# A change to a kernel

A Trainium2 kernel in raw Bass. Each change is traced through the code before it is run; then its result is given, and at the end why.

## The inputs

From the reference program:

~~~python
D_MODEL = 1024
BATCH = 1
SEQ = 256
DEPTH = 2
ATTN_WIDTH = D_MODEL // 2
HEAD_DIM = 64
N_ATTN_HEADS = ATTN_WIDTH // HEAD_DIM
DILATED_PATTERNS = ((128, 1), (512, 4), (2048, 16))
REL_BUCKETS = 32
REL_MAX_DISTANCE = 1024
SSM_WIDTH = D_MODEL - ATTN_WIDTH
SSM_GROUP = 16
SSM_GROUPS = SSM_WIDTH // SSM_GROUP
SSM_STATE = 64
STEP_MIN = 1e-3
STEP_MAX = 1e-1
PEER_HEADS = 8
PEER_KEYS = 128
PEER_EXPERTS = PEER_KEYS * PEER_KEYS
PEER_QUERY_DIM = 128
PEER_TOPK = 16
PEER_CHUNK = 128
EPS = 1e-6
NEG_INF = -1e30
kernel_name = "hybrid_dilated_attn_s5_peer_encoder"
_drawn_inputs = setup_inputs
def setup_inputs(seed: int = 0) -> dict:
    key = jax.random.key(seed)
    ks = jax.random.split(key, 24)
    f32 = jnp.float32
    def nrm(k, shape, scale):
        return jax.random.normal(k, shape, f32) * scale
    mix_in = 3 * ATTN_WIDTH + SSM_WIDTH
    ssm_shape = (DEPTH, 2, SSM_GROUPS, SSM_STATE)
    return {
        "x": nrm(ks[0], (BATCH, SEQ, D_MODEL), 1.0),
        "w_in": nrm(ks[1], (DEPTH, D_MODEL, mix_in), D_MODEL ** -0.5),
        "w_out": nrm(ks[2], (DEPTH, D_MODEL, D_MODEL), D_MODEL ** -0.5),
        "rel_bias": nrm(ks[3], (REL_BUCKETS, N_ATTN_HEADS), 0.5),
        "g_attn": 1.0 + nrm(ks[4], (DEPTH, ATTN_WIDTH), 0.05),
        "g_ssm": 1.0 + nrm(ks[5], (DEPTH, SSM_WIDTH), 0.05),
        "norm_mix": 1.0 + nrm(ks[6], (DEPTH, D_MODEL), 0.05),
        "norm_ffn": 1.0 + nrm(ks[7], (DEPTH, D_MODEL), 0.05),
        "lam_re": -0.5 + nrm(ks[8], ssm_shape, 0.01),
        "lam_im": math.pi * jnp.arange(SSM_STATE, dtype=f32) + nrm(ks[9], ssm_shape, 0.01),
        "log_step": jax.random.uniform(ks[10], (DEPTH, 2, SSM_GROUPS), f32,
                                       minval=math.log(STEP_MIN), maxval=math.log(STEP_MAX)),
        "b_re": nrm(ks[11], (DEPTH, 2, SSM_GROUPS, SSM_STATE, SSM_GROUP), (2 * SSM_GROUP) ** -0.5),
        "b_im": nrm(ks[12], (DEPTH, 2, SSM_GROUPS, SSM_STATE, SSM_GROUP), (2 * SSM_GROUP) ** -0.5),
        "c_re": nrm(ks[13], (DEPTH, 2, SSM_GROUPS, SSM_GROUP, SSM_STATE), (2 * SSM_STATE) ** -0.5),
        "c_im": nrm(ks[14], (DEPTH, 2, SSM_GROUPS, SSM_GROUP, SSM_STATE), (2 * SSM_STATE) ** -0.5),
        "d_skip": nrm(ks[15], (DEPTH, SSM_WIDTH), 1.0),
        "w_glu": nrm(ks[16], (DEPTH, SSM_WIDTH, 2 * SSM_WIDTH), SSM_WIDTH ** -0.5),
        "w_query": nrm(ks[17], (DEPTH, D_MODEL, PEER_HEADS * PEER_QUERY_DIM), D_MODEL ** -0.5),
        "sub_keys": nrm(ks[18], (DEPTH, 2, PEER_HEADS, PEER_KEYS, PEER_QUERY_DIM // 2),
                         (PEER_QUERY_DIM // 2) ** -0.5),
        "expert_u": nrm(ks[19], (DEPTH, PEER_EXPERTS, D_MODEL), D_MODEL ** -0.5),
        "expert_v": nrm(ks[20], (DEPTH, PEER_EXPERTS, D_MODEL), PEER_HEADS ** -0.5),
        "norm_final": 1.0 + nrm(ks[21], (D_MODEL,), 0.05),
    }
def setup_inputs(seed=0):
    import zlib
    import numpy as np
    out = dict(_drawn_inputs(seed))
    spreads = {}
    factors = {}
    for name, (base, spread) in spreads.items():
        noise = np.random.default_rng([zlib.crc32(name.encode()), seed]).standard_normal(out[name].shape)
        drawn = base * np.exp(spread * noise) if base else spread * noise
        out[name] = __import__('jax').numpy.asarray(drawn.astype(out[name].dtype))
    for name, factor in factors.items():
        out[name] = (out[name] * factor).astype(out[name].dtype)
    return out
~~~

## The kernel

This version passes the check below. Parts that the changes do not touch are left out, as marked.

~~~python
import concourse.bass as bass
from concourse import mybir
from contextlib import ExitStack
F32 = mybir.dt.float32
F32R = mybir.dt.float32r
U32 = mybir.dt.uint32
ALU = mybir.AluOpType
ACT = mybir.ActivationFunctionType
AX = mybir.AxisListType
P = 128
D = 1024
S = 256
DEPTH = 2
AW = 512
HD = 64
NH = 8
NQ = 4
DC = D // P
TT = S // P
NT = 8
PAIRS = NT // 2
PH = 8
PK = 128
TOPK = 16
EPS = 1e-6
ROUND = 12582912.0
GRID14 = 768.0
TWO_PI_A = 6.28125
TWO_PI_B = 0.0019353071795864769
INV_TWO_PI = 0.15915494309189535
TWO_PI_BELOW = 6.28318501
HALF_PI = 1.5707963267948966
LOWEST = -3.0e38
NCONST = 3 * P + 32
TOEP = 2 * S
HEAD_UPS = 6
EARLY = HEAD_UPS * PH
AHEAD = 8
# ... lines 39 to 49 left out
def encoder(nc, x, w_in, w_out, w_glu, w_query, keys, expert_u, expert_v, rel_bias, gains,
            norm_final, ssm_par, ssm_b, ssm_c, consts, bucket_rows, out):
    ctx = ExitStack()
    with ctx:
# ... lines 54 to 57 left out
        cst = sb("cst", [P, NCONST])
        ident, antiident, iota = cst[:, 0:P], cst[:, P:2 * P], cst[:, 2 * P:3 * P]
        steps_ab = cst[:, 3 * P:3 * P + 32]
        iota16 = cst[:, 2 * P:2 * P + TOPK]
# ... lines 62 to 64 left out
        eps_c, half_pi_c, one_c = tiny[:, 0:1], tiny[:, 1:2], tiny[:, 2:3]
# ... lines 66 to 73 left out
        v_raw_all = sb("v_raw", [P, 2 * D])
        v_raw = [v_raw_all[:, i * D:(i + 1) * D] for i in range(2)]
        u_all = v_raw_all[:, :].rearrange("p (q r t) -> p q r t", q=NQ, r=2)
        act_w = sb("act_w", [P, 2, S])
        c_more = sb("c_more", [P, 3, NT, 32])
        hot1 = [v_raw[b // 2][:, b % 2 * HOT * PK:(b % 2 + 1) * HOT * PK].rearrange("p (j n) -> p j n", j=HOT)
# ... lines 80 to 85 left out
        early_raw = [u_raw[i][:, :, :].rearrange("p k n -> p (k n)") for i in range(2)] + v_raw
        arena = sb("arena", [P, PK * S])
        gates = arena[:, :].rearrange("p (c t) -> p c t", t=S)
        at = [0]
        def take(words):
            at[0] += words
            assert at[0] <= PK * S
# ... lines 93 to 98 stand in the diff
        slots = take(4 * S)
        c_raw = slots[:, 0:NT * 2 * 32].rearrange("p (n r m) -> p n r m", n=NT, r=2)
# ... lines 101 to 107 stand in the diff
        big = at[0]
        tab = take(2 * NT * S).rearrange("p (s n t) -> p s n t", s=2, n=NT)
        turn_f = take(2 * 2 * S)
        turn = turn_f.rearrange("p (s r t) -> p s r t", s=2, r=2)
        turn2 = take(2 * 2 * S).rearrange("p (s r t) -> p s r t", s=2, r=2)
        drive = take(2 * 2 * S).rearrange("p (s r t) -> p s r t", s=2, r=2)
        state = take(2 * 2 * S).rearrange("p (s r t) -> p s r t", s=2, r=2)
        outc_a = take(2 * 2 * S).rearrange("p (s r t) -> p s r t", s=2, r=2)
        outs_a = take(2 * 2 * S).rearrange("p (s r t) -> p s r t", s=2, r=2)
# ... lines 117 to 122 left out
        b_f = take(NT * 2 * P)
        b_sb = b_f.rearrange("p (n r m) -> p n r m", n=NT, r=2)
        mixT = b_f.rearrange("p (k t) -> p k t", k=DC)
        c_sb0 = take(3 * NT * 32).rearrange("p (j n m) -> p j n m", j=3, n=NT)
# ... lines 127 to 139 stand in the diff
        hT = hT_f.rearrange("p (k t) -> p k t", k=DC)
        mixn = hT_f.rearrange("p (a n) -> p a n", a=TT)
        wq_slot = b_f.rearrange("p (s k n) -> p s k n", s=2, k=DC)
        at[0] = big + DC * D + TT * D + NT * 2 * P
        assert big + DC * D + TT * D >= EARLY * S
        key_slot = take(2 * P).rearrange("p (s n) -> p s n", s=2)
        def again(words):
            return take(words)
# ... lines 148 to 165 left out
        assert at[0] <= stat_end - 32
# ... lines 167 to 177 left out
        s_const = sem("s_const")
        s_memset = sem("s_memset")
# ... lines 180 to 186 left out
        s_par = sem("s_par")
# ... lines 188 to 194 left out
        s_p1 = sem("s_p1")
        s_p2 = sem("s_p2")
        s_p3 = sem("s_p3")
# ... lines 198 to 269 left out
        s_wt = sem("s_wt")
# ... lines 271 to 274 left out
        block = ctx.enter_context(nc.Block())
        def col(ap, i, n=1):
            return ap[:, bass.ds(i, n)]
        def over(ap, n):
# ... lines 279 to 287 stand in the diff
            overlap = bass.AP(toep_d, 0, [[1, P], [TOEP, NH], [1, 3 * P]])
            def load_u(l, c, s):
                sp.dma_start(u_raw[s][:, :, :], expert_u[bass.ds(l * PK + c, 1), :, :]
                             .rearrange("o p n -> (o p) n").rearrange("p (k n) -> p k n", k=DC)).then_inc(s_u_ld[s], 16)
            def load_v(l, c, dst, signal):
                sp.dma_start(dst, expert_v[bass.ds(l * PK + c, 1), :, :]
                             .rearrange("o p n -> (o p) n")).then_inc(signal, 16)
            def load_w(it, kind, n, signal):
                sp.dma_start(w_slot[:, kind:kind + n, :, :],
                             w_in[bass.ds(it, 1), :, kind * D:(kind + n) * D].rearrange("o p n -> (o p) n")
                             .rearrange("p (m k n) -> p m k n", m=n, k=DC)).then_inc(signal, 16)
            def load_c(it):
                sp.dma_start(c_raw, ssm_c[bass.ds(it, 1), :, :].rearrange("o p n -> (o p) n")
                             .rearrange("p (n r m) -> p n r m", n=NT, r=2)).then_inc(s_c_ld, 16)
            def load_b(it, half):
                sp.wait_ge(s_bu, NT * it + 4 + 4 * half)
                n = NT * P
                sp.dma_start(b_f[:, half * n:(half + 1) * n],
                             ssm_b[bass.ds(it, 1), :, half * n:(half + 1) * n].rearrange("o p n -> (o p) n"))\
                    .then_inc(s_b_ld[half], 16)
            def first_load(l, part):
                if part == 0:
                    load_w(l * NQ, 3, 1, s_w_u)
                elif part == 1:
                    load_w(l * NQ, 0, 2, s_w_qk)
                elif part == 2:
                    load_w(l * NQ, 2, 1, s_w_v)
                    load_c(l * NQ)
                else:
                    sp.dma_start(gain[:, :], gains[bass.ds(l, 1), :, :].rearrange("o p n -> (o p) n"))\
# ... lines 318 to 327 stand in the diff
                    sp.wait_ge(s_proj, 3 * it + 4)
                    load_w(it + 1, 3, 1, s_w_u)
                    load_b(it, 1)
# ... lines 331 to 340 left out
                sp.dma_start(w_glu_sb, w_glu[bass.ds(l, 1), :, :].rearrange("o p n -> (o p) n")
                             .rearrange("p (k n) -> p k n", k=4)).then_inc(s_wglu, 16)
                sp.wait_ge(s_y, 4 + (l + 1) * NT * NQ)
                sp.dma_start(w_out_sb, w_out[bass.ds(l, 1), :, :].rearrange("o p n -> (o p) n")
                             .rearrange("p (k n) -> p k n", k=DC)).then_inc(s_wout, 16)
                def first_u(k):
                    sp.dma_start(early_raw[k], expert_u[bass.ds(l * PK + k, 1), :, :]
# ... lines 348 to 353 left out
                def load_head(h, s):
                    ih = l * PH + h
                    sp.dma_start(wq_slot[:, s, :, :], w_query[bass.ds(ih, 1), :, :]
                                 .rearrange("o p n -> (o p) n").rearrange("p (k n) -> p k n", k=DC))\
                        .then_inc(s_wq[s], 16)
                    sp.dma_start(key_slot[:, s, :], keys[bass.ds(ih, 1), :, :]
# ... lines 360 to 363 left out
                def next_v(c, s):
                    sp.wait_ge(s_v_lo, l * PK + c - 1)
                    load_v(l, c, v_raw[s], s_v_ld[s])
                def early_v(c, k):
                    load_v(l, c, early_raw[k], s_vu_ld[k] if k < 2 else s_v_ld[k - 2])
                def early_u(c, k):
                    sp.dma_start(early_raw[k], expert_u[bass.ds(l * PK + c, 1), :, :]
# ... lines 371 to 381 left out
                with sp.Fori(0, PH // 2 - 1) as hp:
# ... lines 383 to 386 left out
                for c in range(EARLY, EARLY + AHEAD):
                    sp.wait_ge(s_u_lo, l * PK + c - (3 if c < EARLY + 2 else 1))
                    load_u(l, c, c % 2)
                for s in range(2):
                    sp.wait_ge(s_u_lo, l * PK + EARLY + AHEAD - 1 + s)
# ... lines 392 to 395 left out
                with sp.Fori(0, EARLY // 4 - 1) as i:
                    for k in range(4):
                        sp.wait_ge(s_v_lo, l * PK + i * 4 + k + 1)
                        early_v(i * 4 + k + 4, k)
                for s in range(2):
                    sp.wait_ge(s_v_lo, l * PK + EARLY - 3 + s)
# ... lines 402 to 407 stand in the diff
                    if j == 0:
                        sp.wait_ge(s_wt, l * PK + FIRST_READ)
                        sp.dma_start(xs_f, x_d.ap()).then_inc(s_xback, 16)
                    elif more and j < 5:
                        first_load(l + 1, j - 1)
                with sp.Fori(0, (PK - EARLY - AHEAD - 10) // 2) as i:
                    for s in range(2):
                        next_v(i * 2 + s + EARLY + 10, s)
                        next_u(i * 2 + s + EARLY + AHEAD + 10, s)
                for c in range(PK - AHEAD, PK):
                    next_v(c, c % 2)
            for part in range(4):
                first_load(0, part)
            with sp.Fori(0, DEPTH - 1) as l:
# ... lines 422 to 429 left out
        def _(pe):
            pe.wait_ge(s_const, 16)
# ... lines 432 to 441 left out
            with pe.Fori(0, DEPTH) as l:
# ... lines 443 to 469 left out
                def b_pair(q, p):
# ... lines 471 to 475 left out
                    pe.wait_ge(s_pp, it * NT + 2 * p + 2)
# ... lines 477 to 483 left out
                def c_pair(q, p):
# ... lines 485 to 488 left out
                    pe.wait_ge(s_outc, 2 + it * NT + 2 * p + 2)
                    pe.wait_ge(s_outs, 2 + it * NT + 2 * p + 2)
                    for j, (kind, part) in enumerate(((0, 0), (1, 1), (2, 0), (2, 1))):
                        for n in (2 * p, 2 * p + 1):
                            k, o = n % 4, n // 4 * S
                            src = (outc, outs, outs, outc)[j][n % 4]
                            m = pe.matmul(ps[32 * k:32 * k + 32, 7, o:o + S], c_sb[q % 2][:, kind, n, :],
                                          src[:, part, :], start=(j == 0), stop=(j == 3))
                            if j == 3:
                                m.then_inc(s_y, 1)
                def scores(q, head):
# ... lines 500 to 502 left out
                    for a in range(TT):
                        dst = ps[:, SCORE_BANK[head], a * S:(a + 1) * S]
                        pe.matmul(dst, antiident, bias[:, bass.ds(q * 2 + head, 1), P - a * P:P - a * P + S]
# ... lines 506 to 531 left out
                def attention(q, s, late):
                    if (s, late) == (0, True):
# ... lines 534 to 536 left out
                    if (s, late) == (1, False):
                        scores(q, 1)
                    if (s, late) == (2, False):
                        prob_transposes(q, 0)
                    if (s, late) == (2, True):
# ... lines 542 to 575 left out
                for a in range(TT):
                    for half in range(2):
                        for k in range(4):
                            m = pe.matmul(ps[:, 2 * a + half, :], yT[:, k, a * P:(a + 1) * P],
                                          w_glu_sb[:, k, half * AW:(half + 1) * AW],
# ... lines 581 to 617 left out
                def down(c, s, first=False, last=False):
                    n = l * PK + c
                    pe.wait_ge(s_v_lo, n + 1)
                    pe.wait_ge(s_wt, n + 1)
                    terms = ((0, 0), (0, 1), (1, 0))
                    for a in range(TT):
                        for j, (wp, vp) in enumerate(terms):
                            for half in range(2):
                                m = pe.matmul(ps[:, 2 * a + half, :], w_hl[s][:, wp, a * P:(a + 1) * P],
                                              v_hl[s][:, vp, half * 512:(half + 1) * 512],
                                              start=(first and j == 0), stop=(last and j == 2))
# ... lines 629 to 656 left out
                with pe.Fori(0, PH // 2 - 1) as hp:
# ... lines 658 to 672 left out
                for t in range(N_BATCH):
# ... lines 674 to 681 left out
                    if t % GAP_AHEAD == GAP_AHEAD - 3 and ahead < AHEAD:
# ... lines 683 to 686 left out
                assert ahead == AHEAD
                down(0, 0, first=True)
                down(1, 1)
                with pe.Fori(0, EARLY // 2 - 1) as i:
                    for s in range(2):
                        down(i * 2 + s + 2, s)
                with pe.Fori(0, (PK - EARLY) // 8 - 1) as i:
                    for j in range(8):
# ... lines 695 to 698 left out
                        up_ahead(c + AHEAD, j, early_hl[j % 2])
                for c in range(PK - AHEAD, PK):
                    down(c, c % 2, last=(c == PK - 1))
        @block.scalar
        def _(act):
            AHEAD_BANK = (6, 6, 7, 7, 4, 4, 5, 5)
            AHEAD_HALF = (0, 1, 0, 1, 0, 1, 0, 1)
            def fenced(func=ACT.Copy):
                act.activation(fence[0:1, 0:1], fence[0:1, 1:2], func)
# ... lines 708 to 718 stand in the diff
                table_of(ACT.Sqrt)
                act.wait_ge(s_layer, 1 + l)
                for a in range(TT):
                    act.wait_ge(s_xin, 16 * (a + 1))
                    squares(xs[:, a, :], D, a, turn_f)
# ... lines 724 to 738 stand in the diff
                    act.activation(tab[:, 1, tiles, :], tab[:, 0, tiles, :], ACT.Abs)
                    act.drain()
                    act.activation(tab[:, 0, tiles, :], tab[:, 0, tiles, :], ACT.Sin, scale=TWO_PI_BELOW)
                    act.activation(tab[:, 1, tiles, :], tab[:, 1, tiles, :], ACT.Sin, scale=-TWO_PI_BELOW,
                                   bias=half_pi_c).then_inc(s_tab, 1)
# ... lines 744 to 750 left out
                def copy_qk(q):
                    act.wait_ge(s_proj, 3 + 3 * (l * NQ + q) + 2)
                    act.activation(qT, ps[:, 0, 0:S], ACT.Copy, scale=HD ** -0.5)
# ... lines 754 to 759 left out
                def copy_c(q):
                    it = l * NQ + q
                    act.wait_ge(s_c_tmp, 1 + it + 1)
                    if q >= 2:
                        act.wait_ge(s_y, 4 + (it - 1) * NT)
                    act.activation(c_sb[q % 2][:, 0, :, :], c_tmp[:, 0, :, :], ACT.Copy)
                    act.activation(c_sb[q % 2][:, 1, :, :], c_tmp[:, 0, :, :], ACT.Copy, scale=-1.0)
                    act.activation(c_sb[q % 2][:, 2, :, :], c_tmp[:, 2, :, :], ACT.Copy).then_inc(s_c, 1)
                def exps(q, head):
                    act.wait_ge(s_max, (l * NQ + q) * 2 + head + 1)
                    for a in range(TT):
                        s = 2 * head + a
                        m = act.activation(probs[:, s, :], ps[:, SCORE_BANK[head], a * S:(a + 1) * S], ACT.Exp,
                                           bias=stat[:, 8 + s:9 + s], accum_out=stat[:, 12 + s:13 + s])
# ... lines 774 to 776 left out
                    act.activation(pT, ps[:, SCORE_BANK[head], :].rearrange("p (s a n) -> p s a n", s=2, a=TT), ACT.Copy)\
                        .then_inc(s_pT, 1)
                def gelu_y(q):
                    act.drain()
# ... lines 781 to 790 stand in the diff
                for q in range(NQ):
                    more = q + 1 < NQ
                    angles(q * PAIRS + 3)
                    if q:
                        gelu_y(q - 1)
                    if more:
# ... lines 797 to 799 left out
                    if more:
                        angles(q * PAIRS + 4)
                    copy_probs(q, 0)
                    if more:
                        angles(q * PAIRS + 5)
                        copy_qk(q + 1)
                    copy_probs(q, 1)
                    if more:
                        copy_c(q + 1)
                        angles(q * PAIRS + 6)
# ... lines 810 to 812 left out
                for a in range(TT):
                    squares(attn[:, a, :], AW, 16 + 2 * a, probs_f[:, a * AW:(a + 1) * AW])
                for a in range(TT):
                    act.wait_ge(s_glu, l * TT + a + 1)
                    act.activation(ssm[:, a, :], ps[:, 2 * a + 1, :], ACT.Sigmoid).then_inc(s_sig, 1)
                    table_of(ACT.Sqrt)
                    act.drain()
                    act.wait_ge(s_ssm, l * TT + a + 1)
                    squares(ssm[:, a, :], AW, 17 + 2 * a, probs_f[:, a * AW:(a + 1) * AW])
                    act.drain()
                    act.activation(stat[:, 20 + 2 * a:22 + 2 * a], stat[:, 16 + 2 * a:18 + 2 * a], ACT.Sqrt,
                                   bias=eps_c, scale=1.0 / AW).then_inc(s_rms, 1)
# ... lines 825 to 844 left out
                table_of(ACT.Sqrt)
                for a in range(TT):
                    act.wait_ge(s_x1, TT * l + a + 1)
                    squares(xs[:, a, :], D, a, probs_f)
                    act.drain()
                    act.activation(stat[:, 2 + a:3 + a], stat[:, a:a + 1], ACT.Sqrt, bias=eps_c,
                                   scale=1.0 / D).then_inc(s_rms, 1)
# ... lines 852 to 858 left out
                def gelu_early(c, s):
# ... lines 860 to 862 left out
                    act.activation(gates[:, bass.ds(c, 1), :].rearrange("p o t -> p (o t)"), ps[:, 4 + s, 0:S],
                                   ACT.Gelu).then_inc(s_gelu, 1)
                def gelu(c, j):
# ... lines 866 to 868 left out
                    act.wait_ge(s_wt, n - 1)
# ... lines 870 to 880 left out
                def head(h, s, following, nth, last=False):
                    for j in range(HEAD_UPS):
                        c, k = h * HEAD_UPS + j, s * HEAD_UPS + j
                        if not last or j < HEAD_UPS - 3:
# ... lines 885 to 896 left out
                with act.Fori(0, PH // 2 - 1) as hp:
# ... lines 898 to 900 left out
                head(PH - 1, 1, False, 3 * PH // 2 - 3, last=True)
                act.wait_ge(s_topd, l + 1)
                act.activation(sel[:, 2, :, :, :], sel[:, 2, :, :, :], ACT.Exp).then_inc(s_gexp, 1)
# ... lines 904 to 909 left out
                def hot_second(t):
# ... lines 911 to 913 left out
                    for j in range(HOT):
                        o = t * HOT + j
                        act.activation(apart[:, j, :], iota, ACT.Square, scale=-1.0, bias=sel_T[:, 1, o:o + 1])
                    act.drain()
                    act.activation(hot2[t % 3], apart[:, :, :], ACT.Relu, scale=-1.0, bias=one_c)\
# ... lines 919 to 931 left out
                act.wait_ge(s_u_mm, 2 + l * PK + EARLY + AHEAD)
                with act.Fori(0, EARLY // 4) as i:
# ... lines 934 to 938 left out
                def late(i, j, ups):
                    c = i * 8 + j + EARLY
                    if j % 2 == 0:
                        gelu(c, j)
                        gelu(c + 1, j + 1)
                    high_v(c, j % 2, v_raw[j % 2], s_v_ld[j % 2], l * V_LD + EARLY_LD + i * 4 + j // 2 + 1)
# ... lines 945 to 953 stand in the diff
            act.wait_ge(s_layer, 1 + DEPTH)
            for a in range(TT):
                if a:
# ... lines 957 to 959 left out
            act.activation(stat[:, 2:4], stat[:, 0:2], ACT.Sqrt, bias=eps_c, scale=1.0 / D).then_inc(s_rms, 1)
        @block.vector
        def _(dve):
# ... lines 963 to 966 left out
            dve.memset(half_pi_c, HALF_PI).then_inc(s_memset, 1)
# ... lines 968 to 974 left out
            dve.sem_inc(s_bu, NT)
            for counter in (s_layer, s_c, s_c_tmp, s_qk_sb, s_v_sb, s_attn, s_pT, s_pv, s_ysum, s_yT,
                            s_ptr, s_sc, s_sc_sb, s_sc_used):
# ... lines 978 to 983 stand in the diff
                    dve.reciprocal(stat[:, 4 + a:5 + a], stat[:, 2 + a:3 + a])
                    dve.drain()
                    dve.tensor_scalar(xn[:, a, :], xs[:, a, :], stat[:, 4 + a:5 + a], None, ALU.mult)\
                        .then_inc(s_xn, 1)
                def gained(dst, a, g, transposed, count, done):
                    for j in range(2):
                        dve.wait_ge(transposed, count + 2 * a + j + 1)
                        tt(dst[:, 4 * j:4 * j + 4, a * P:(a + 1) * P],
                           ps[:, 2 * a + j, :].rearrange("p (c t) -> p c t", c=4),
                           g[:, 4 * j:4 * j + 4].unsqueeze(2).broadcast_to([P, 4, P]), ALU.mult).then_inc(done, 1)
                for a in range(TT):
                    normed(a, 6 * l + a + 1)
# ... lines 996 to 1037 stand in the diff
                    some = angle[:, q * NT + 2 * p:q * NT + 2 * p + 2, :]
                    shape = [P, 2, 16, 16]
                    a_part = some[:, :, 0:16].unsqueeze(3).broadcast_to(shape)
                    b_part = some[:, :, 16:32].unsqueeze(2).broadcast_to(shape)
                    dve.drain()
                    if q:
                        done = 2 + l * NQ * NT + 2 * (g - PAIRS + 1)
                        dve.wait_ge(s_outc, done)
                        dve.wait_ge(s_outs, done)
                    tt(tab[:, 0, tiles, :].rearrange("p n (a b) -> p n a b", a=16), a_part, b_part, ALU.add)
                    dve.drain()
                    dve.tensor_scalar(tab[:, 1, tiles, :], tab[:, 0, tiles, :], ROUND, ROUND, ALU.add, ALU.subtract)
                    dve.drain()
                    tt(tab[:, 0, tiles, :], tab[:, 0, tiles, :], tab[:, 1, tiles, :], ALU.subtract)\
                        .then_inc(s_turns, 1)
                def two(j, n):
                    return over(tab[:, j, n % NT, :], 2)
                def turn_in(q, n):
                    s, it = n % 2, l * NQ + q
                    if s == 0:
                        dve.wait_ge(s_tab, it * PAIRS + n // 2 + 1)
                    dve.wait_ge(s_bu, NT + it * NT + n + 1)
                    dve.wait_ge(s_drive, it * NT + n + 1)
                    src = ps[:, 5 + s, :].rearrange("p (r t) -> p r t", r=2)
                    tt(turn[:, s, :, :], src, two(1, n), ALU.mult)
                    tt(turn2[:, s, :, :], src, two(0, n), ALU.mult).then_inc(s_pp, 1)
                def scan(q, n):
                    s, it = n % 2, l * NQ + q
                    dve.wait_ge(s_drive, 2 + it * NT + n + 1)
                    dve.wait_ge(s_outc, it * NT + n + 1)
                    dve.wait_ge(s_outs, it * NT + n + 1)
                    r_all = ps[:, MAG_BANK, q * NT + n:q * NT + n + 1].broadcast_to([P, S])
                    for r in range(2):
                        dve.tensor_tensor_scan(state[:, s, r, :], r_all, drive[:, s, r, :], 0.0,
                                               ALU.mult, ALU.add).then_inc(s_state, 1)
# ... lines 1073 to 1077 left out
                def attn_out(q):
# ... lines 1079 to 1081 left out
                    for s in range(4):
                        m = dve.tensor_scalar(attn[:, s % 2, (q * 2 + s // 2) * HD:(q * 2 + s // 2 + 1) * HD],
# ... lines 1084 to 1086 left out
                def y_sum(q):
                    it = l * NQ + q
                    dve.wait_ge(s_y, 4 + (it + 1) * NT)
                    dve.scalar_tensor_tensor(ysum[:, 0, :], u_all[:, q, 0, :], d_skip[:, q:q + 1], ps[:, 7, 0:S],
                                             ALU.mult, ALU.add)
                    dve.drain()
                    dve.wait_ge(s_yT, 1 + it)
# ... lines 1094 to 1103 stand in the diff
                tt(re, mag, cos, ALU.mult)
                tt(im, mag, sin, ALU.mult)
                tt(den, lr, lr, ALU.mult)
                tt(tmp, li, li, ALU.mult)
                dve.drain()
                dve.tensor_scalar(re, re, -1.0, None, ALU.add)
                tt(den, den, tmp, ALU.add)
                dve.drain()
                dve.reciprocal(den, den)
                tt(f_re, re, lr, ALU.mult)
                tt(tmp, im, li, ALU.mult)
                dve.drain()
                tt(f_re, f_re, tmp, ALU.add)
                tt(f_im, im, lr, ALU.mult)
                dve.drain()
                tt(tmp, re, li, ALU.mult)
                dve.drain()
                tt(f_im, f_im, tmp, ALU.subtract)
                tt(f_re, f_re, den, ALU.mult)
                dve.drain()
                tt(f_im, f_im, den, ALU.mult)
# ... lines 1125 to 1132 stand in the diff
                        for j in range(2):
                            turn_in((g + 1) // PAIRS, (g + 1) % PAIRS * 2 + j)
                    if q and s == 0:
                        attn_out(q - 1)
# ... lines 1137 to 1144 left out
                    if g + 3 < NQ * PAIRS:
                        block_turns(g + 3)
                attn_out(NQ - 1)
                y_sum(NQ - 1)
                def gated_mix(a):
# ... lines 1150 to 1155 left out
                    dve.tensor_scalar(mixn[:, a, 0:AW], attn[:, a, :], stat[:, r:r + 1], None, ALU.mult)
                    dve.tensor_scalar(mixn[:, a, AW:D], ssm[:, a, :], stat[:, r + 1:r + 2], None, ALU.mult)\
                        .then_inc(s_mixn, 1)
                def add_x(a, half):
                    dve.wait_ge(s_wo, 4 * l + 2 * a + half + 1)
                    o = xs[:, a, half * 512:(half + 1) * 512]
                    m = tt(o, o, ps[:, 4 + 2 * a + half, :], ALU.add)
                    if half:
                        m.then_inc(s_x1, 1)
                def low_h(a):
                    dve.wait_ge(s_hhi, TT * l + a + 1)
                    cols = slice(a * P, (a + 1) * P)
                    tt(h_hl[:, 1, :, cols], hT[:, :, cols], h_hl[:, 0, :, cols].bitcast(F32), ALU.subtract)\
# ... lines 1169 to 1197 left out
                with dve.Fori(0, PH) as h:
# ... lines 1199 to 1207 left out
                    tt(cand, t16[:, 0, :, :].unsqueeze(3).broadcast_to([P, TT, 16, 16]),
                       t16[:, 1, :, :].unsqueeze(2).broadcast_to([P, TT, 16, 16]), ALU.add)
# ... lines 1210 to 1216 left out
                    tt(sel[:, 2, :, bass.ds(h, 1), :].rearrange("p a o j -> p a (o j)"), top,
                       top[:, :, 0:1].broadcast_to([P, TT, TOPK]), ALU.subtract)
# ... lines 1219 to 1221 left out
                    tt(pick_r, rank_f.unsqueeze(2).broadcast_to([P, 4 * TOPK, TOPK]), over(iota16, 4 * TOPK), ALU.is_equal)
                    dve.drain()
                    for b in range(2):
                        tt(pick[:, b, :, :, :], pick[:, b, :, :, :],
                           i16[:, b, :, :].unsqueeze(2).broadcast_to([P, TT, TOPK, TOPK]), ALU.mult)
                    dve.drain()
                    for b in range(2):
                        dve.tensor_reduce(sel[:, b, :, bass.ds(h, 1), :].rearrange("p a o j -> p a (o j)"),
                                          pick[:, b, :, :, :], AX.X, ALU.add)
# ... lines 1231 to 1233 left out
                dve.tensor_reduce(gsum, sel[:, 2, :, :, :], AX.X, ALU.add)
# ... lines 1235 to 1237 left out
                tt(sel[:, 2, :, :, :], sel[:, 2, :, :, :], gsum.unsqueeze(3).broadcast_to([P, TT, PH, TOPK]),
                   ALU.mult).then_inc(s_sel, 1)
                def hot_rows(t):
                    b = t % BATCHES
                    dve.wait_ge(s_hot_free, l * N_BATCH + t + 1)
                    tt(hot1[b], ps[:, 3, iota_ps_cols].unsqueeze(1).broadcast_to([P, HOT, PK]),
                       sel_T[:, 0, t * HOT:(t + 1) * HOT].unsqueeze(2).broadcast_to([P, HOT, PK]),
                       ALU.is_equal).then_inc(s_hot1, 1)
                    if t % 2 == 0:
                        dve.wait_ge(s_hot_free, l * N_BATCH + t + 2)
                        tt(hot2[t % 3], ps[:, 3, iota_ps_cols].unsqueeze(1).broadcast_to([P, HOT, PK]),
                           sel_T[:, 1, t * HOT:(t + 1) * HOT].unsqueeze(2).broadcast_to([P, HOT, PK]),
                           ALU.is_equal).then_inc(s_hot2[0], 1)
                def low_ahead(j):
                    dve.wait_ge(s_u_hi, l * PK + EARLY + j + 1)
                    dve.wait_ge(s_u_lo, l * PK + EARLY + j)
                    tt(early_hl[j % 4][:, 1, :, :], u_raw[j % 2][:, :, :], early_hl[j % 4][:, 0, :, :].bitcast(F32),
                       ALU.subtract).then_inc(s_u_lo, 1)
# ... lines 1256 to 1271 left out
                def low_v(c, s, raw):
                    dve.wait_ge(s_v_hi, l * PK + c + 1)
                    tt(v_hl[s][:, 1, :], raw, v_hl[s][:, 0, :].bitcast(F32), ALU.subtract)\
                        .then_inc(s_v_lo, 1)
                def low_u(c, s):
                    dve.wait_ge(s_u_hi, l * PK + c + 1)
                    tt(u_hl[s][:, 1, :, :], u_raw[s][:, :, :], u_hl[s][:, 0, :, :].bitcast(F32), ALU.subtract)\
                        .then_inc(s_u_lo, 1)
                def weights_early(c, s):
                    dve.wait_ge(s_v_mm, 2 + l * PK + c - 1)
                    g = gates[:, bass.ds(c, 1), :].rearrange("p o t -> p (o t)")
                    dve.tensor_scalar(w_hl[s][:, 0, :], g, 1.0, None, ALU.mult)
                    dve.drain()
                    tt(w_hl[s][:, 1, :], g, w_hl[s][:, 0, :].bitcast(F32), ALU.subtract).then_inc(s_wt, 1)
                def weights(c, s):
                    n = l * PK + c
                    dve.wait_ge(s_gelu, 2 + n + 1)
                    dve.wait_ge(s_v_mm, 2 + n - 1)
                    g = gates[:, bass.ds(c, 1), :].rearrange("p o t -> p (o t)")
                    tt(w_hl[s][:, 0, :], act_w[:, s, :], g, ALU.mult)
                    tt(act_w[:, s, :], act_w[:, s, :], g, ALU.mult)
                    dve.drain()
                    tt(w_hl[s][:, 1, :], act_w[:, s, :], w_hl[s][:, 0, :].bitcast(F32), ALU.subtract)\
                        .then_inc(s_wt, 1)
                dve.drain()
                with dve.Fori(0, EARLY // 4) as i:
                    for k in range(4):
                        weights_early(i * 4 + k, k % 2)
# ... lines 1300 to 1311 stand in the diff
                dve.wait_ge(s_v_mm, 2 + (l + 1) * PK)
                dve.wait_ge(s_xback, 16 * (l + 1))
                for a in range(TT):
                    for half in range(2):
                        o = xs[:, a, half * 512:(half + 1) * 512]
                        m = tt(o, o, ps[:, 2 * a + half, :], ALU.add)
# ... lines 1318 to 1327 left out
        def _(pool):
            def tt(o, a, b, op):
                return pool.tensor_tensor(o, a, b, op)
            def low_early(l, c, k):
                pool.wait_ge(s_u_hi, l * PK + c + 1)
                tt(early_hl[k][:, 1, :, :], early_raw[k].rearrange("p (k n) -> p k n", k=DC),
                   early_hl[k][:, 0, :, :].bitcast(F32), ALU.subtract).then_inc(s_u_lo, 1)
            def low_ahead(l, j):
                pool.wait_ge(s_u_hi, l * PK + EARLY + j + 1)
                tt(early_hl[j % 4][:, 1, :, :], u_raw[j % 2][:, :, :],
                   early_hl[j % 4][:, 0, :, :].bitcast(F32), ALU.subtract).then_inc(s_u_lo, 1)
            with pool.Fori(0, DEPTH) as l:
                def c_terms(q):
                    it = l * NQ + q
                    def f(i):
                        return sm[:, i, q * NT:(q + 1) * NT].unsqueeze(2).broadcast_to([P, NT, 32])
# ... lines 1344 to 1348 left out
                    tt(fence[:, 3:4], fence[:, 4:5], fence[:, 4:5], ALU.add)
# ... lines 1350 to 1354 left out
                    tt(c_tmp[:, 0, :, :], c_tmp[:, 0, :, :], c_tmp[:, 1, :, :], ALU.subtract)
                    tt(c_tmp[:, 2, :, :], c_tmp[:, 2, :, :], c_tmp[:, 3, :, :], ALU.add).then_inc(s_c_tmp, 1)
                def drives(q, n):
                    s, it = n % 2, l * NQ + q
                    pool.wait_ge(s_pp, 2 + it * NT + n + 1)
                    pool.wait_ge(s_state, 2 * (it * NT + n) + 2)
                    tt(drive[:, s, 0, :], turn[:, s, 0, :], turn2[:, s, 1, :], ALU.add)
                    tt(drive[:, s, 1, :], turn[:, s, 1, :], turn2[:, s, 0, :], ALU.subtract).then_inc(s_drive, 1)
                def turn_out(q, n):
                    it = l * NQ + q
                    pool.wait_ge(s_state, 4 + 2 * (it * NT + n + 1))
                    pool.wait_ge(s_y, it * NT + n + 1)
                    for dst, j, done in ((outc, 1, s_outc), (outs, 0, s_outs)):
                        tt(dst[n % 4], state[:, n % 2, :, :], over(tab[:, j, n, :], 2), ALU.mult).then_inc(done, 1)
# ... lines 1369 to 1379 left out
                with pool.Fori(0, EARLY_LD) as i:
# ... lines 1381 to 1385 left out
                for t in range(N_BATCH):
                    pool.wait_ge(s_hot1, l * N_BATCH + t + 1)
                    tt(hot1[t % BATCHES], hot1[t % BATCHES], sel_T[:, 2, t * HOT:(t + 1) * HOT].unsqueeze(2)
                       .broadcast_to([P, HOT, PK]), ALU.mult).then_inc(s_gated, 1)
def kernel(x, w_in, w_out, rel_bias, g_attn, g_ssm, norm_mix, norm_ffn, lam_re, lam_im, log_step,
# ... lines 1391 to 1412 left out
    steps = np.broadcast_to(np.asarray(log_step)[..., None], (L, 2, 32, 64))
# ... lines 1414 to 1423 left out
    a_b = a_b.reshape(L * NQ, P, NT * 2 * P)
    a_c = a_c.reshape(L * NQ, P, NT * 2 * 32)
# ... lines 1426 to 1454 left out
~~~

## The check

Each version is built for the chip and then run in the instruction-level simulator with its race detector on. The run must end, and the outputs must be finite and agree with the reference within bounds. A version can fail by a data race, a semaphore race, a deadlock, NaN or inf, wrong values, a read of memory that it has not written, or a refusal by the build. The simulator fills memory that was never written with NaN and refuses most reads of bytes that still belong to an earlier tile.

## Change 1, to the kernel above

~~~diff
--- before.py
+++ after.py
@@ -93,6 +93,10 @@
             return arena[:, at[0] - words:at[0]]
         xs_f = take(TT * D)
         xs = xs_f.rearrange("p (a n) -> p a n", a=TT)
+        angle = take(NQ * NT * 32).rearrange("p (n j) -> p n j", j=32)
+        par = take(3 * 32).rearrange("p (k n) -> p k n", k=3)
+        sm = take(24 * 32).rearrange("p (k n) -> p k n", k=24)
+        PAR_READ = -(-at[0] // S)
         w_slot_f = take(DC * 512)
         w_slot = w_slot_f.rearrange("p (m k n) -> p m k n", k=DC, m=4)
         w_glu_sb = w_slot_f.rearrange("p (k n) -> p k n", k=4)
@@ -101,7 +105,9 @@
         qT, kT = (slots[:, i * S:(i + 1) * S] for i in (2, 3))
         ssm = slots.rearrange("p (a n) -> p a n", a=TT)
         v_sb = take(TT * P).rearrange("p (a n) -> p a n", a=TT)
-        attn = take(TT * AW).rearrange("p (a n) -> p a n", a=TT)
+        attn_f = take(TT * AW)
+        attn = attn_f.rearrange("p (a n) -> p a n", a=TT)
+        angle_t = attn_f.rearrange("p (n j) -> p n j", j=32)
         bias_f = take(NH * 3 * P)
         FIRST_READ = -(-at[0] // S)
         bias = bias_f.rearrange("p (h n) -> p h n", h=NH)
@@ -127,13 +133,9 @@
         probs_f = take(4 * S)
         probs = probs_f.rearrange("p (s t) -> p s t", s=4)
         c_tmp = take(4 * NT * 32).rearrange("p (j n m) -> p j n m", j=4, n=NT)
-        angle_t = probs_f.rearrange("p (n j) -> p n j", j=32)
         pT = take(2 * S).rearrange("p (s a t) -> p s a t", s=2, a=TT)
         yT = take(4 * S).rearrange("p (k t) -> p k t", k=4)
         ysum = take(2 * S).rearrange("p (s t) -> p s t", s=2)
-        angle = take(NQ * NT * 32).rearrange("p (n j) -> p n j", j=32)
-        par = take(3 * 32).rearrange("p (k n) -> p k n", k=3)
-        sm = take(24 * 32).rearrange("p (k n) -> p k n", k=24)
         stat = take(32)
         stat_end = at[0]
         hT_f = take(DC * S)
@@ -279,9 +281,10 @@
             return ap.unsqueeze(1).broadcast_to([ap.shape[0], n, ap.shape[1]])
         @block.sync
         def _(sp):
+            sp.dma_start(par, ssm_par[0:1, :, :, :].rearrange("o p k n -> (o p) k n")).then_inc(s_par, 16)
+            sp.dma_start(cst[:, :], consts).then_inc(s_const, 16)
             for a in range(TT):
                 sp.dma_start(xs[:, a, :], x[a * P:(a + 1) * P, :]).then_inc(s_xin, 16)
-            sp.dma_start(cst[:, :], consts).then_inc(s_const, 16)
             sp.wait_ge(s_relones, 1)
             sp.dma_start(rel_sb[0:32, :], rel_bias).then_inc(s_rel, 16)
             sp.dma_start(rows_sb, bucket_rows).then_inc(s_rel, 16)
@@ -318,10 +321,11 @@
                         .then_inc(s_gain, 16)
                     sp.wait_ge(s_toep_d, 16)
                     sp.dma_start(bias, overlap).then_inc(s_bias, 16)
+            def load_par(l):
+                sp.dma_start(par, ssm_par[bass.ds(l, 1), :, :, :].rearrange("o p k n -> (o p) k n"))\
+                    .then_inc(s_par, 16)
             def layer(l, more):
                 sp.wait_ge(s_layer, 1 + l)
-                sp.dma_start(par, ssm_par[bass.ds(l, 1), :, :, :].rearrange("o p k n -> (o p) k n"))\
-                    .then_inc(s_par, 16)
                 with sp.Fori(0, NQ - 1) as q:
                     it = l * NQ + q
                     load_b(it, 0)
@@ -402,6 +406,8 @@
                     load_u(l, EARLY + AHEAD + s, s)
                 for s in range(2):
                     next_v(EARLY + s, s)
+                sp.wait_ge(s_wt, l * PK + PAR_READ)
+                load_par(l + 1 if more else l)
                 for j in range(8):
                     next_v(EARLY + j + 2, j % 2)
                     next_u(EARLY + AHEAD + j + 2, j % 2)
@@ -708,11 +714,24 @@
             def table_of(func):
                 act.drain()
                 act.activation(fence[0:1, 0:1], fence[0:1, 1:2], func)
+            def step_sizes(l):
+                act.wait_ge(s_par, 16 * (l + 1))
+                act.activation(sm[:, 0, :], par[:, 2, :], ACT.Exp).then_inc(s_p1, 1)
+            def step_powers(l):
+                act.wait_ge(s_p2, l + 1)
+                act.activation(sm[:, 3, :], sm[:, 2, :], ACT.Exp)
+                act.activation(sm[:, 9, :], sm[:, 7, :], ACT.Sin, scale=TWO_PI_BELOW)
+                act.activation(sm[:, 8, :], sm[:, 7, :], ACT.Abs)
+                act.drain()
+                act.activation(sm[:, 10, :], sm[:, 8, :], ACT.Sin, scale=-TWO_PI_BELOW, bias=half_pi_c)\
+                    .then_inc(s_p3, 1)
+            act.wait_ge(s_memset, 1)
+            step_sizes(0)
+            step_powers(0)
             act.wait_ge(s_toep_mm, 1)
             act.activation(toep_sb, ps[0:NH, 0, :], ACT.Copy).then_inc(s_toep_sb, 1)
             act.wait_ge(s_toep_sb, 1)
             act.dma_start(toep_d.ap(), toep_sb).then_inc(s_toep_d, 16)
-            act.wait_ge(s_memset, 1)
             def squares(src, n, j, scratch):
                 return act.activation(scratch[:, 0:n], src, ACT.Square, accum_out=stat[:, j:j + 1])
             with act.Fori(0, DEPTH) as l:
@@ -724,15 +743,7 @@
                     act.drain()
                     act.activation(stat[:, 2 + a:3 + a], stat[:, a:a + 1], ACT.Sqrt, bias=eps_c,
                                    scale=1.0 / D).then_inc(s_rms, 1)
-                act.wait_ge(s_par, 16 * (l + 1))
-                act.activation(sm[:, 0, :], par[:, 2, :], ACT.Exp).then_inc(s_p1, 1)
-                act.wait_ge(s_p2, l + 1)
-                act.activation(sm[:, 3, :], sm[:, 2, :], ACT.Exp)
-                act.activation(sm[:, 9, :], sm[:, 7, :], ACT.Sin, scale=TWO_PI_BELOW)
-                act.activation(sm[:, 8, :], sm[:, 7, :], ACT.Abs)
-                act.drain()
-                act.activation(sm[:, 10, :], sm[:, 8, :], ACT.Sin, scale=-TWO_PI_BELOW, bias=half_pi_c)\
-                    .then_inc(s_p3, 1)
+                table_of(ACT.Sin)
                 def angles(g):
                     tiles = slice(g % PAIRS * 2, g % PAIRS * 2 + 2)
                     act.wait_ge(s_turns, l * NQ * PAIRS + g + 1)
@@ -781,10 +792,10 @@
                     act.wait_ge(s_ysum, 1 + l * NQ + q + 1)
                     fenced(ACT.Gelu)
                     act.activation(yT[:, q, :], ysum[:, 1, :], ACT.Gelu).then_inc(s_yT, 1)
+                angles(0)
                 copy_u(0)
+                angles(1)
                 copy_qk(0)
-                angles(0)
-                angles(1)
                 copy_v(0)
                 angles(2)
                 copy_c(0)
@@ -945,9 +956,16 @@
                     if ups:
                         high_u(c + AHEAD, j % 2, i * 4 + j // 2 + EARLY_LD + AHEAD // 2)
                 last = (PK - EARLY) // 8 - 1
-                with act.Fori(0, last) as i:
+                for j in range(8):
+                    late(0, j, True)
+                    if j == 0:
+                        act.wait_ge(s_wt, l * PK + PAR_READ)
+                        step_sizes(l + 1)
+                    if j == 3:
+                        step_powers(l + 1)
+                with act.Fori(0, last - 1) as i:
                     for j in range(8):
-                        late(i, j, True)
+                        late(i + 1, j, True)
                 for j in range(8):
                     late(last, j, False)
             table_of(ACT.Sqrt)
@@ -978,6 +996,53 @@
                 dve.sem_inc(counter, 1)
             def tt(o, a, b, op):
                 return dve.tensor_tensor(o, a, b, op)
+            lr, li, step = par[:, 0, :], par[:, 1, :], sm[:, 0, :]
+            theta, sig, mag, turns, whole, phi = (sm[:, i, :] for i in (1, 2, 3, 4, 5, 7))
+            n_all = NQ * NT
+            def wide(i):
+                return sm[:, i, :].unsqueeze(2).broadcast_to([P, n_all, 32])
+            ab = over(steps_ab, n_all)
+            def step_angles(l):
+                dve.wait_ge(s_p1, l + 1)
+                tt(theta, li, step, ALU.mult)
+                tt(sig, lr, step, ALU.mult)
+                dve.drain()
+                dve.tensor_scalar(turns, theta, INV_TWO_PI, None, ALU.mult)
+                dve.drain()
+                dve.tensor_scalar(whole, turns, ROUND, ROUND, ALU.add, ALU.subtract)
+                dve.drain()
+                dve.scalar_tensor_tensor(theta, whole, -TWO_PI_A, theta, ALU.mult, ALU.add)
+                dve.drain()
+                dve.scalar_tensor_tensor(theta, whole, -TWO_PI_B, theta, ALU.mult, ALU.add)
+                dve.drain()
+                dve.tensor_scalar(sm[:, 6, :], theta, INV_TWO_PI, None, ALU.mult)
+                dve.drain()
+                dve.tensor_scalar(sm[:, 6, :], sm[:, 6, :], 0.5, -0.5, ALU.min, ALU.max)
+                dve.drain()
+                dve.tensor_copy(phi, sm[:, 6, :]).then_inc(s_p2, 1)
+            def fine_angles(part):
+                if part == 0:
+                    dve.drain()
+                    dve.tensor_scalar(sm[:, 11, :], sm[:, 6, :], GRID14, GRID14, ALU.add, ALU.subtract)
+                    dve.drain()
+                    tt(sm[:, 12, :], sm[:, 6, :], sm[:, 11, :], ALU.subtract)
+                    dve.drain()
+                    tt(angle, wide(11), ab, ALU.mult)
+                if part == 1:
+                    dve.drain()
+                    dve.tensor_scalar(angle_t, angle, ROUND, ROUND, ALU.add, ALU.subtract)
+                    dve.drain()
+                    tt(angle, angle, angle_t, ALU.subtract)
+                if part == 2:
+                    dve.drain()
+                    tt(angle_t, wide(12), ab, ALU.mult)
+                if part == 3:
+                    dve.drain()
+                    tt(angle, angle, angle_t, ALU.add)
+            dve.wait_ge(s_const, 16)
+            step_angles(0)
+            for part in range(4):
+                fine_angles(part)
             with dve.Fori(0, DEPTH) as l:
                 def normed(a, count):
                     dve.wait_ge(s_rms, count)
@@ -996,42 +1061,6 @@
                 dve.wait_ge(s_gain, 16 * (l + 1))
                 for a in range(TT):
                     gained(hT, a, g_mix, s_tr, 8 * l, s_hT)
-                lr, li, step = par[:, 0, :], par[:, 1, :], sm[:, 0, :]
-                theta, sig, mag, turns, whole, phi = (sm[:, i, :] for i in (1, 2, 3, 4, 5, 7))
-                dve.wait_ge(s_p1, l + 1)
-                tt(theta, li, step, ALU.mult)
-                tt(sig, lr, step, ALU.mult)
-                dve.drain()
-                dve.tensor_scalar(turns, theta, INV_TWO_PI, None, ALU.mult)
-                dve.drain()
-                dve.tensor_scalar(whole, turns, ROUND, ROUND, ALU.add, ALU.subtract)
-                dve.drain()
-                dve.scalar_tensor_tensor(theta, whole, -TWO_PI_A, theta, ALU.mult, ALU.add)
-                dve.drain()
-                dve.scalar_tensor_tensor(theta, whole, -TWO_PI_B, theta, ALU.mult, ALU.add)
-                dve.drain()
-                dve.tensor_scalar(sm[:, 6, :], theta, INV_TWO_PI, None, ALU.mult)
-                dve.drain()
-                dve.tensor_scalar(sm[:, 6, :], sm[:, 6, :], 0.5, -0.5, ALU.min, ALU.max)
-                dve.drain()
-                dve.tensor_copy(phi, sm[:, 6, :]).then_inc(s_p2, 1)
-                dve.tensor_scalar(sm[:, 11, :], sm[:, 6, :], GRID14, GRID14, ALU.add, ALU.subtract)
-                dve.drain()
-                dve.tensor_tensor(sm[:, 12, :], sm[:, 6, :], sm[:, 11, :], ALU.subtract)
-                dve.drain()
-                n_all = NQ * NT
-                def wide(i):
-                    return sm[:, i, :].unsqueeze(2).broadcast_to([P, n_all, 32])
-                ab = over(steps_ab, n_all)
-                tt(angle, wide(11), ab, ALU.mult)
-                dve.drain()
-                dve.tensor_scalar(angle_t, angle, ROUND, ROUND, ALU.add, ALU.subtract)
-                dve.drain()
-                tt(angle, angle, angle_t, ALU.subtract)
-                dve.drain()
-                tt(angle_t, wide(12), ab, ALU.mult)
-                dve.drain()
-                tt(angle, angle, angle_t, ALU.add)
                 def block_turns(g):
                     q, p = divmod(g, PAIRS)
                     tiles = slice(2 * p, 2 * p + 2)
@@ -1094,10 +1123,13 @@
                     tt(ysum[:, 1, :], ysum[:, 0, :], ps[:, 7, S:2 * S][:, ::-1], ALU.add).then_inc(s_ysum, 1)
                 dve.wait_ge(s_tr, 8 * l + 4)
                 dve.memset(fence[:, 2:3], 0.0)
-                for g in range(3):
-                    block_turns(g)
+                block_turns(0)
+                block_turns(1)
                 dve.wait_ge(s_p3, l + 1)
                 dve.tensor_copy(ps[:, MAG_BANK, 0:n_all], mag)
+                turn_in(0, 0)
+                turn_in(0, 1)
+                block_turns(2)
                 sin, cos = sm[:, 9, :], sm[:, 10, :]
                 re, im, den, tmp = (sm[:, i, :] for i in (13, 14, 15, 16))
                 f_re, f_im, nf_re, nf_im = (sm[:, i, :] for i in (17, 18, 19, 20))
@@ -1125,8 +1157,6 @@
                 dve.tensor_scalar(nf_re, f_re, -1.0, None, ALU.mult)
                 dve.drain()
                 dve.tensor_scalar(nf_im, f_im, -1.0, None, ALU.mult).then_inc(s_coef, 1)
-                turn_in(0, 0)
-                turn_in(0, 1)
                 for g in range(NQ * PAIRS):
                     q, s = divmod(g, PAIRS)
                     if g + 1 < NQ * PAIRS:
@@ -1300,12 +1330,20 @@
                         low_v(i * 4 + k, k % 2, early_raw[k])
                 dve.wait_ge(s_gates, 4 + (l + 1) * N_BATCH)
                 dve.memset(fence[:, 2:3], 0.0)
-                with dve.Fori(0, (PK - EARLY) // 8 - 1) as i:
+                def late(i, j):
+                    c = i * 8 + j + EARLY
+                    weights(c, j % 2)
+                    low_v(c, j % 2, v_raw[j % 2])
+                    low_u(c + AHEAD, j % 2)
+                for j in range(8):
+                    late(0, j)
+                    if j == 1:
+                        step_angles(l + 1)
+                    if j in (2, 3, 4, 5):
+                        fine_angles(j - 2)
+                with dve.Fori(0, (PK - EARLY) // 8 - 2) as i:
                     for j in range(8):
-                        c = i * 8 + j + EARLY
-                        weights(c, j % 2)
-                        low_v(c, j % 2, v_raw[j % 2])
-                        low_u(c + AHEAD, j % 2)
+                        late(i + 1, j)
                 for c in range(PK - AHEAD, PK):
                     weights(c, c % 2)
                     low_v(c, c % 2, v_raw[c % 2])
~~~

### Trace

1. The hunks, in order.
 - Arena head: `angle`, `par` and `sm` move to just after `xs`; `PAR_READ` is new.
 - `attn` becomes a view of `attn_f`; `angle_t` moves from `probs_f` onto `attn_f`. `FIRST_READ` is recomputed from the shifted `at[0]`.
 - Arena tail: the old takes of `angle`, `par` and `sm` go.
 - SP start: `par` of layer 0 and `cst` are loaded first.
 - SP `layer`: the `par` load leaves the head. `load_par` is called after a wait for `s_wt` at `PAR_READ`.
 - ACT: `step_sizes` and `step_powers` run in a prologue and inside the first `late` group; `table_of(ACT.Sin)` is added; `angles(0)` and `angles(1)` move.
 - DVE: `step_angles` and `fine_angles` run in a prologue and in the first `late` group; `turn_in(0, 0)` and `turn_in(0, 1)` move ahead of the coefficients, `block_turns(2)` after them; the loop trip count drops by one.

2. Arena offsets in words, S = 256. `xs_f` ends at 2048, `angle` (1024) at 3072, `par` (96) at 3168, `sm` (768) at 3936. `PAR_READ` = ceil(3936/256) = 16. `w_slot_f` (4096) ends at 8032, `slots` (1024) at 9056, `v_sb` (256) at 9312, `attn_f` (1024) at 10336, `bias_f` (3072) at 13408. `FIRST_READ` = ceil(13408/256) = 53. Before the change the end was 13408 - 1888 = 11520, which gives 45. The line `FIRST_READ = -(-at[0] // S)` therefore moves from 45 to 53, across `EARLY` = 6 * 8 = 48.

3. Does the arena still fit? After `big`, `tab` and six 1024-word buffers take 10240, `b_f` 2048, then 768 + 1024 + 1024 + 512 + 1024 + 512 + 32 = 4896. The new `stat_end` is 13408 + 17184 = 30592, the same as before, and `hT_f` ends at 32640, under 32768. The overlay restarts at `big + 12288` = 25696 and reaches 25952 after `key_slot`. The assertion `at[0] <= stat_end - 32` now leaves 4608 words where it left 6496. The takes between are left out, so this assertion cannot be decided here.

4. Prologue order. ACT waits for `s_memset` before using `half_pi_c`, then for `s_par` at 16, then `Exp` increments `s_p1`. DVE waits for `s_const`, then `s_p1` at 1, computes `phi`, increments `s_p2`, and ACT answers with `s_p3`. `par` is the first SP load and needs nothing. No cycle appears. The write of `angle_t` lands in `attn`, which layer 0 has not written yet.

5. `MAG_BANK` is filled after `s_p3`, before `turn_in(0, 0)`. `turn_in` waits for `s_tab` at `it * PAIRS + 1`, which ACT raises from `angles(0)` after `s_turns` 1; DVE has already issued `block_turns(0)`. `s_bu` and `s_drive` waits remain inside it. `block_turns(2)` writes tiles 4 and 5, while `turn_in` for 0 and 1 reads tiles 0 and 1. Nothing conflicts there.

6. Reload of the parameters. SP waits for `s_wt` at `l * PK + 16` before `load_par`, so the 16 gate rows that cover words 0 to 4095 have been read by DVE. ACT repeats that wait before writing `sm[:, 0, :]`. `angle_t` covers words 9312 to 10335, rows 36 to 40. DVE, which reads these rows in `weights_early`, writes them after `weights(51)` and behind a drain. PE works from `w_hl`, not from `gates`. For layer 1, `load_par(l)` supplies the third `s_par` increment that `step_sizes(2)` expects. These accesses close.

7. The changed `FIRST_READ` needs its own trace, since SP waits on it with loads still pending. Before the loop SP issues `next_v(EARLY + s, s)`, chunks 48 and 49. In `for j in range(8)`, trip j = 0 issues `next_v(50, 0)` and `next_u(58, 0)`, then `sp.wait_ge(s_wt, l * PK + FIRST_READ)`, which is 53 for l = 0. Chunk 51 of `expert_v` comes from `next_v(EARLY + j + 2, j % 2)` at j = 1, after this wait.

8. Who brings `s_wt` to 53? `weights_early` adds 48, one per chunk 0 to 47. `weights(48)` makes 49, 49 makes 50, 50 makes 51, 51 makes 52, and `weights(52)` makes 53. Could the counter carry an offset? The printed waits `pe.wait_ge(s_wt, n + 1)` in `down` and `act.wait_ge(s_wt, n - 1)` in `gelu` fit a zero start, unlike the `2 +` on `s_v_mm`, and the printed seeding list does not hold `s_wt`.

9. DVE order in `late(0, j)` is `weights(c)`, `low_v(c)`, `low_u(c + AHEAD)`. At j = 3: `weights(51)` leaves `s_wt` at 52, then `low_v(51, ...)` executes `dve.wait_ge(s_v_hi, l * PK + c + 1)`, 52. Only past it is j = 4, `weights(52)`, reached. An engine's stream does not pass its own wait.

10. Who raises `s_v_hi` to 52? ACT at `late(0, 3)` calls `high_v(51, 1, v_raw[1], s_v_ld[1], l * V_LD + EARLY_LD + 0 + 1 + 1)`, the second late load into `v_raw[1]`; the first was chunk 49. That second load is chunk 51, which SP has not issued. Could another load supply the count? Chunk 50 uses `v_raw[0]` and `s_v_ld[0]`; the early loads are covered by `EARLY_LD`. None is left.

11. The cycle is then: SP waits for `weights(52)`; DVE waits in `low_v(51)` for ACT; ACT waits for the load of chunk 51; SP issues this load only after its wait. With 45 the count was reached inside `weights_early`, so the old wait closed. PE cannot help: `down(51)` needs `s_v_lo` 52 from the same `low_v`.

12. Other places. The trip counts hold: `act.Fori(0, last - 1)` with last = 9 plus the peeled group and the final one give 80 chunks; DVE has 8 + 8 * 8 + 8 = 80. The three SP load buffers per trip are unchanged.

13. Ranking. The overlay assertion in step 3 is possible but rests on unseen sizes. The cycle of steps 7 to 11 is certain on every schedule and arises in layer 0, before any output. The forecast is a deadlock at the SP wait for `s_wt` 53.

Verdict before the run: it deadlocks (chance of passing: 4 in 100).

### Result

The version deadlocked.

~~~text
DeadlockException: Deadlock detected!
simulate(): machine quiescent with 6 timeline(s) still parked — deadlock:
  Core 0: DVE waits for ACT, ACT waits for SP, SP waits for DVE.
  The program has branches, so an instruction said to be still to come may never run.
  Core 0: DVE is stuck at I-7942 (TensorTensor, kernel.py:998): s_v_hi (Sem193) is 51 and must be >= 52. ACT I-5751 (Activation, kernel.py:869) adds 1 on each pass of its loop, and ACT is stuck in that loop at I-5837; 27 more instructions would add to it.
  Core 0: ACT is stuck at I-5837 (EventSemaphore, just before kernel.py:869): s_v_ld1 (Sem187) is 208 and must be >= 224. SP I-340 (DMACopy, kernel.py:296) adds 16 on each pass of its loop, and SP is stuck in that loop at I-403; 23 more instructions would add to it.
  Core 0: SP is stuck at I-403 (DMACopy, kernel.py:416): s_wt (Sem199) is 52 and must be >= 53. DVE I-7789 (TensorTensor, kernel.py:998) adds 1 on each pass of its loop, and DVE is stuck in that loop at I-7942; 27 more instructions would add to it.
  Core 0: PL is stuck at I-9629 (FusedRegOps, just before kernel.py:1368): s_pp (Sem137) is 34 and must be >= 35. DVE I-6403 (TensorTensor, kernel.py:998) adds 1 on each pass of its loop, and DVE is stuck in that loop at I-7942; 31 more instructions would add to it.
  Core 0: PE is stuck at I-3770 (EventSemaphore, just before kernel.py:632): s_v_lo (Sem195) is 51 and must be >= 52. DVE I-7795 (TensorTensor, kernel.py:998) adds 1 on each pass of its loop, and DVE is stuck in that loop at I-7942; 27 more instructions would add to it.
~~~

## Trying a fix

Steps 7 to 11 found it: SP waits for s_wt 53 (now 52), DVE for s_v_hi 52 (51), ACT for s_v_ld1 224 (208), chunk 51's load. The wait must follow trip j = 1's loads; the xs_f load and first_load parts must move with it. PAR_READ, 16, needs no move.

~~~diff
--- before.py
+++ after.py
@@ -412,9 +412,9 @@
                     next_v(EARLY + j + 2, j % 2)
                     next_u(EARLY + AHEAD + j + 2, j % 2)
-                    if j == 0:
+                    if j == 1:
                         sp.wait_ge(s_wt, l * PK + FIRST_READ)
                         sp.dma_start(xs_f, x_d.ap()).then_inc(s_xback, 16)
-                    elif more and j < 5:
-                        first_load(l + 1, j - 1)
+                    elif more and 1 < j < 6:
+                        first_load(l + 1, j - 2)
                 with sp.Fori(0, (PK - EARLY - AHEAD - 10) // 2) as i:
                     for s in range(2):
~~~

Before the wait SP has now issued v chunk 51 and u chunk 59, the last loads that DVE needs before weights(52), so s_wt can reach 53. All four first_load parts still follow the wait, on trips 2 to 5 of 8. The left-out next_u wait likely closes as well. The main risk is a second fault, hidden until now, in the reloaded parameters or in layer 1's reordered start. Chance of passing: 85 in 100.

The patched version passed the check.

The patched version passed, so the cycle is gone. It cures the fault: the count asked for is the same, after the loads it depends on. "must move with it" is too strong: `xs_f` ends at word 2048 and only `first_load` part 3 loads `bias`, so the rest could stay behind a lower wait; the patch holds them all behind 53. The `next_u` wait was a guess at a left-out line. The patched version was not run on a chip.

## Why change 1 failed

The deciding rule, in code and message, is that an engine's stream does not pass its own semaphore wait, so the count it waits for may not depend on a load, or on any other instruction, that the same stream issues later. Before the change `FIRST_READ` was 45, within the 48 that `weights_early` alone supplies. A chip would hang too (not run): the Trainium skill on debugging hangs lists unsatisfiable semaphore waits as a cause.

The trace in hindsight. The forecast was right, and steps 7 to 11 decided it. One side remark is false: step 12, "The three SP load buffers per trip are unchanged". The printed trip calls `next_v` and `next_u` for s = 0 and 1, so four raw buffers are loaded. Step 3 left the assertion `at[0] <= stat_end - 32` open because takes are unprinted; the program was built, which settles it. Step 8 inferred the zero start of `s_wt` from printed waits and a partly printed seeding list; the value 52 confirms it.

To carry over. When buffers are moved in an arena and a wait threshold is computed from the offset, recompute the threshold and check that the increments up to it can all occur without anything that the waiting engine issues after that wait.
